# A change to a kernel

A Trainium2 kernel in raw Bass for eight cores. Each change is traced through the code before it is run; then its result is given, and at the end why.

## The inputs

From the reference program:

~~~python
D_MODEL = 1024
BATCH = 1
SEQ = 1024
DEPTH = 1
N_META = 16
HEAD_DIM = 64
CONV_WIDTH = D_MODEL // 4
CONV_HEADS = CONV_WIDTH // HEAD_DIM
CONV_K = 3
POOL_WIDTH = D_MODEL // 4
POOL_WINDOWS = (2, 4, 8, 16)
N_POOL_GROUPS = len(POOL_WINDOWS)
PG = POOL_WIDTH // N_POOL_GROUPS
ATTN_WIDTH = D_MODEL // 2
ATTN_HEADS = ATTN_WIDTH // HEAD_DIM
MIX_WIDTH = CONV_WIDTH + POOL_WIDTH + ATTN_WIDTH
IN_WIDTH = 3 * CONV_WIDTH + POOL_WIDTH + 3 * ATTN_WIDTH
D_FF = 4 * D_MODEL
Q_BLOCK = 128
EPS = 1e-6
SPLITS = (CONV_WIDTH, 2 * CONV_WIDTH, 3 * CONV_WIDTH,
          3 * CONV_WIDTH + POOL_WIDTH,
          3 * CONV_WIDTH + POOL_WIDTH + ATTN_WIDTH,
          3 * CONV_WIDTH + POOL_WIDTH + 2 * ATTN_WIDTH)
kernel_name = "hybrid_conv_pool_stickbreak_trunk"
_drawn_inputs = setup_inputs
def setup_inputs(seed: int = 0) -> dict:
    key = jax.random.key(seed)
    ks = jax.random.split(key, 12)
    f32 = jnp.float32
    nrm = lambda k, s: jax.random.normal(k, s, f32)
    return {
        "x": nrm(ks[0], (BATCH, SEQ, D_MODEL)),
        "meta_tokens": nrm(ks[1], (N_META, D_MODEL)),
        "g_mix": 1.0 + 0.02 * nrm(ks[2], (DEPTH, D_MODEL)),
        "w_in": nrm(ks[3], (DEPTH, D_MODEL, IN_WIDTH)) * D_MODEL ** -0.5,
        "w_conv": nrm(ks[4], (DEPTH, CONV_K, CONV_WIDTH)) * CONV_K ** -0.5,
        "w_pool": nrm(ks[5], (DEPTH, N_POOL_GROUPS, PG, PG)) * PG ** -0.5,
        "pool_scale": 1.0 + 0.02 * nrm(ks[6], (DEPTH, POOL_WIDTH)),
        "w_out": nrm(ks[7], (DEPTH, MIX_WIDTH, D_MODEL)) * MIX_WIDTH ** -0.5,
        "g_mlp": 1.0 + 0.02 * nrm(ks[8], (DEPTH, D_MODEL)),
        "w_up": nrm(ks[9], (DEPTH, D_MODEL, D_FF)) * D_MODEL ** -0.5,
        "w_down": nrm(ks[10], (DEPTH, D_FF, D_MODEL)) * D_FF ** -0.5,
        "g_final": 1.0 + 0.02 * nrm(ks[11], (D_MODEL,)),
    }
def setup_inputs(seed=0):
    import zlib
    import numpy as np
    out = dict(_drawn_inputs(seed))
    spreads = {}
    factors = {'meta_tokens': 2.744,
     'g_mix': 2.988,
     'pool_scale': 31.506,
     'g_mlp': 13.403,
     'g_final': 7.973}
    for name, (base, spread) in spreads.items():
        noise = np.random.default_rng([zlib.crc32(name.encode()), seed]).standard_normal(out[name].shape)
        drawn = base * np.exp(spread * noise) if base else spread * noise
        out[name] = __import__('jax').numpy.asarray(drawn.astype(out[name].dtype))
    for name, factor in factors.items():
        out[name] = (out[name] * factor).astype(out[name].dtype)
    return out
~~~

## The kernel

This version passes the check below. Parts that the changes do not touch are left out, as marked.

~~~python
from contextlib import ExitStack
import concourse.bass as bass
from concourse import mybir
F32 = mybir.dt.float32
F32R = mybir.dt.float32r
BF16 = mybir.dt.bfloat16
ALU = mybir.AluOpType
AXIS = mybir.AxisListType
ACT = mybir.ActivationFunctionType
P = 128
BANK = 512
EPS = 1e-6
CORES = 8
D, SEQ, N_META, D_FF = 1024, 1024, 16, 4096
HD, CONV, POOL, ATTN = 64, 256, 256, 512
WINDOWS = (2, 4, 8, 16)
MASKED = -float(2 ** 40)
KT = D // P
LP = N_META + SEQ
NB = SEQ // P
OWN = P // NB
HALO = 2 * OWN
PAIRS = ATTN // P
PW = 2 * P
Z_BANKS = (2, 3, 4, 7)
Z_RING = len(Z_BANKS)
Y_BANK = 5
OUT_BANKS = (6, 1)
UP_BANKS = (0, 7, 2)
TURN_BANKS = (3, 4)
H_BANKS = (3, 2, 4, 5)
SUM_BANKS = (5, 6)
V_CHUNKS = 4
Q_AT = V_CHUNKS
POOL_AT = Q_AT + PAIRS
K_AT = POOL_AT + 2
CONV_UNITS = [("cc", 0), ("cx", 0), ("cb", 0), ("cc", 1), ("cx", 1), ("cb", 1)]
CONV_AT = K_AT + PAIRS
OUT_AT = CONV_AT + len(CONV_UNITS)
DEEP_AT = OUT_AT + 3
MLP_AT = OUT_AT + KT
FG = D_FF // BANK
MLP = [("up", f, j) for j0 in (0, 2) for f in (0, 1) for j in (j0, j0 + 1)] + [("up", 2, j) for j in range(4)]
# ... lines 44 to 46 left out
CHUNKS = MLP_AT + len(MLP)
CW = 1024
WHOLE_KEYS = 3
K_SPLIT = N_META + P * WHOLE_KEYS
Q_WHOLE = PW - 2 * OWN * WHOLE_KEYS
HEAD_X = 272
HEAD_G = BANK + HEAD_X
HEAD_W = HEAD_G + D // P
ROW_RING = 4
ROW_OWN, ROW_META, ROWS = NB, NB + 1, NB + 2
G_MIX, G_MLP, SCALE, TAPS, NVEC = 0, 8, 16, 18, 24
def chunk_of(kind, f, j):
    return MLP_AT + MLP.index((kind, f, j))
def trunk(nc, head_in, xt, x_rows, vecs, w_pool, g_final, w_all, out):
    cursor = [-(-nc.sbuf_base // 64) * 64]
    def region(size):
        start = cursor[0]
        cursor[0] += -(-size // 32) * 32
        return start
    def at(name, shape, dt, offset):
        return nc.alloc_sbuf_tensor_at(name, shape, dt, offset=offset)
    XT = region(2 * KT * LP * 4)
    VR = region((NB + 1) * ATTN * 4)
    KR = region(2 * PAIRS * LP * 4)
    QR = region(2 * PAIRS * PW * 4)
    AR = region(2 * V_CHUNKS * CW * 4)
    RB = region(LP * 4)
    KF = region(2 * K_SPLIT * 4)
    RING = region(3 * 2 * CW * 4)
    RAW = region(4 * CW * 4)
    HI_LO = 2 * CW * 4
    RING_B = 3
    RING_C = 7
    FEAT = XT + RING_C * HI_LO
    xt_hl = at("xt_hl", [P, 2, KT, LP], F32R, XT)
# ... lines 82 to 86 left out
    KHALF = 2 * LP * 4
    x_pack = at("x_pack", [P, 2, KT, P], F32R, KR + 2 * KHALF)
    META_LO = 32
    x_meta = at("x_meta", [P, KT, META_LO + N_META], F32R, KR)
    v_meta = at("v_meta", [P, ATTN], F32, KR + 2048)
    diag_hi = at("diag_hi", [P, LP], F32R, KR + 4096)
    diag_lo = at("diag_lo", [P, LP], F32R, KR + 4096 + LP * 4)
    k_hl = [at(f"k_hl{p}", [P, 2, K_SPLIT], F32R, KR + p * KHALF) for p in range(PAIRS)]
    k_tail = [at(f"k_tail{p}", [P, LP - K_SPLIT], F32, KR + p * KHALF + 2 * K_SPLIT * 4) for p in range(PAIRS)]
    Q_AT_END = KR + 3 * KHALF + 2 * K_SPLIT * 4 + (LP - K_SPLIT) * 4
    q_tail = at("q_tail", [P, PAIRS, Q_WHOLE], F32, Q_AT_END)
    q_hi = at("q_hi", [P, PAIRS, PW], F32R, QR)
    q_lo = at("q_lo", [P, PAIRS, PW], F32R, QR + PAIRS * PW * 4)
    r_row = at("r_row", [P, LP], F32, RB)
    x_tok = at("x_tok", [P, D], F32, RB)
    kf = at("kf", [P, 2, K_SPLIT], F32, KF)
    ones = at("ones", [P, P], F32, KF)
# ... lines 104 to 112 left out
    later = at("later", [P, 2, 2, PW], F32, o + 20480)
# ... lines 114 to 121 left out
    g_final_b = at("g_final_b", [P, D], F32, o + 24576)
    o_sum = at("o_sum", [P, D], F32, o + 28672)
    h = at("h", [P, D], F32, VR)
    junk = at("junk", [P, D], F32, VR + 4096)
    o_buf = at("o_buf", [P, D], F32, VR + 8192)
    o_gain = at("o_gain", [P, D], F32, VR + 12288)
    o = KR + 2 * KHALF + 2 * KT * P * 4
    un = at("un", [P, NB, HALO], F32, o)
    win_a = at("win_a", [P, NB, HALO], F32, o + 1024)
    win_b = at("win_b", [P, NB, HALO], F32, o + 2048)
    pooled = at("pooled", [P, 2, P], F32, o + 3072)
    o = KR + 3 * CW * 4
    cc = at("cc", [P, NB, OWN + 2], F32, o)
    prod = at("prod", [P, NB, OWN + 2], F32, o + 576)
    r_sq = at("r_sq", [P, NB, OWN + 2], F32, o + 1152)
    conv = at("conv", [P, NB, OWN], F32, o + 1728)
# ... lines 138 to 144 left out
    raw = [at(f"raw{i}", [P, CW], F32, RAW + i * 4096) for i in range(4)]
    raw += [at(f"raw{i}", [P, CW], F32, KR + (i - 4) * 4096) for i in range(4, 7)]
    raw += [at(f"raw{i}", [P, CW], F32, KR + 2 * KHALF + (i - 7) * 4096) for i in range(7, 11)]
    EXTRA = region(3 * CW * 4)
# ... lines 149 to 151 left out
    RING_DEEP = len(ring_deep)
    def const(name, shape, dt):
        n = 1
        for s in shape[1:]:
            n *= s
        return at(name, shape, dt, region(n * (2 if dt == BF16 else 4)))
# ... lines 158 to 163 left out
    mixed = const("mixed", [P, 4, P], F32)
# ... lines 165 to 170 left out
    H_SPLITS = range(MLP_AT, MLP_AT + 6)
    RAW_AT = DEEP_AT + 1
    RAW_RING = (11, 12, 13, 14, 0, 1, 2, 3)
    RAW_DEEP = (4, 5, 6, 11, 12, 13, 14, 0, 1, 2, 7, 8, 9, 10, 3)
    def raw_slot(n):
        if n < POOL_AT:
            return n % 4
        return RAW_RING[(n - POOL_AT) % len(RAW_RING)] if n < RAW_AT else RAW_DEEP[(n - RAW_AT) % len(RAW_DEEP)]
    def raw_before(n):
        return max((i for i in range(n) if raw_slot(i) == raw_slot(n)), default=None)
    def loaded(n):
        return 16 * sum(raw_slot(i) == raw_slot(n) for i in range(n + 1))
    def parts(n):
        if n < V_CHUNKS:
            return tuple(w[:, 2 * n:2 * n + 2, :].rearrange("p k n -> p (k n)") for w in (wv_hi, wv_lo))
        hi, lo = ring_b[n % RING_B] if n < DEEP_AT else ring_deep[(n - DEEP_AT) % RING_DEEP]
        return hi[:], lo[:]
    K_CUTS = [(0, K_SPLIT), (K_SPLIT, 320), (K_SPLIT + 320, 320)]
    ROW_CUTS = [(5, N_META, BANK), (6, N_META + BANK, BANK), (7, 0, N_META)]
    K_UNITS = [("k", p, c) for p in range(PAIRS) for c in range(3)]
    UNITS = [("pool", 0), ("pool", 1)] + K_UNITS[:2] + [("map", 0)] + K_UNITS[2:] + CONV_UNITS
    UNIT_ATTN = UNITS.index(("k", 2, 0))
    UNIT_CONV = UNITS.index(("cc", 0))
    X_PARTS = [(0, 0, HEAD_X), (0, HEAD_X, 256), (0, HEAD_X + 256, LP - HEAD_X - 256)] + [(k, 0, LP) for k in range(1, KT)]
    FIRST = sum(k == 0 for k, _, _ in X_PARTS)
    WARM_STEPS = 10
    def value_raw(k):
        return head[:, 0:ATTN] if k == 0 else raw[k // 2][:, (k % 2) * ATTN:(k % 2 + 1) * ATTN]
    def x_part(i):
        k, c0, w = X_PARTS[i]
        return head[:, ATTN:ATTN + w] if i == 0 else x_raw[:, k, c0:c0 + w]
    def x_gain(k):
        return head[:, HEAD_G + k:HEAD_G + k + 1]
    TILES = [(7, 6, 5), (4,), (3,), (2,), (1,), (0,), (-1,)]
    NT = len(TILES)
    SLOTS = 2 * NT
    WHOLE_FROM = NT
    def first(b):
        return max(b, 0)
    def width(b):
        return PW - 2 * OWN * first(b)
    def rows(b):
        return P if b >= 0 else N_META
    def keys(b):
        return slice(N_META + P * b, N_META + P * (b + 1)) if b >= 0 else slice(0, N_META)
    def offset(t, b):
        return sum(2 * width(i) for i in TILES[t % NT] if i > b)
    def cols(t):
        return sum(2 * width(i) for i in TILES[t % NT])
    def trows(t):
        return rows(TILES[t % NT][-1])
    def piece(view, t, b, a):
        o = offset(t, b) + a * width(b)
        return view[0:rows(b), o:o + width(b)]
    def both(view, t, b):
        o = offset(t, b)
        return view[0:rows(b), o:o + 2 * width(b)].rearrange("p (a n) -> p a n", a=2)
    STEPS = [(u, k) for u in range(UNIT_ATTN, len(UNITS)) for k in range(KT)]
    SHARES = {-1: 12, 0: 12, 1: 12, 2: 12, 3: 8, 4: 8, 5: 8, 6: 8, 7: 8, 8: 8}
    OUT_SLOTS = {0: 10, 1: 11, 2: 12, 3: 13}
    def steps_in(s):
        begin = sum(n for i, n in SHARES.items() if i < s)
        return STEPS[begin:begin + SHARES.get(s, 0)]
    def units_in(s):
        return [u for u, k in steps_in(s) if k == KT - 1]
    def out_in(s):
        return [k for k, i in OUT_SLOTS.items() if i == s]
    def chunk_unit(u):
        kind, i = UNITS[u][:2]
        return {"pool": POOL_AT, "k": K_AT}[kind] + i if kind in ("pool", "k") else CONV_AT + u - UNIT_CONV
    def halved(u):
        return UNITS[u][0] == "k" and UNITS[u][2] == 0
    def k_rank(u):
        return sum(halved(i) for i in range(u))
    def last_unit(n):
        return max(u for u in range(len(UNITS)) if UNITS[u][0] != "map" and chunk_unit(u) == n)
    def splits_after(u):
        return [n for n in range(POOL_AT + RING_B, DEEP_AT) if last_unit(n - RING_B) == u]
    EARLY_SPLITS = {11: (0, 1), 12: (2, 3), 13: (4,)}
    def splits_in(s):
        return ([n for u in units_in(s - 1) for n in splits_after(u)] + [DEEP_AT + i for i in EARLY_SPLITS.get(s, ())])
    SPLITS = list(range(Q_AT, POOL_AT + RING_B)) + [n for u in range(UNIT_ATTN) for n in splits_after(u)]
    SPLITS += [n for s in range(SLOTS) for n in splits_in(s)] + list(range(H_SPLITS[0], CHUNKS))
    assert sorted(SPLITS) == list(range(Q_AT, CHUNKS))
    def split_rank(n):
        return SPLITS.index(n) + 1
    def quarter(i):
        return slice((i % 2) * PW, (i % 2 + 1) * PW)
    AHEAD = 4
    LAST_TURN = chunk_of("up", FG - 1, 3) + AHEAD + 4
    UP_END = {chunk_of("up", f, 3): f for f in range(FG)}
    with ExitStack() as ctx:
        psum = ctx.enter_context(nc.psum_tensor("psum", [P, 8, BANK], F32))
        def sem(name):
            return ctx.enter_context(nc.semaphore(name))
# ... lines 266 to 268 left out
        head_loaded, wv_first_made, packed, zeros_made = sem("head_loaded"), sem("wv_first_made"), sem("packed"), sem("zeros_made")
        raw_loaded = [sem(f"raw_loaded{i}") for i in range(len(raw))]
        wv_hi_done, wv_lo_done = sem("wv_hi_done"), sem("wv_lo_done")
        consts_made, tri_made, dve_step, pool_step = sem("consts_made"), sem("tri_made"), sem("dve_step"), sem("pool_step")
        hi_done, lo_done, out_used, mlp_used = sem("hi_done"), sem("lo_done"), sem("out_used"), sem("mlp_used")
        x_hi_done, x_lo_done, sq_made, sq_zero = sem("x_hi_done"), sem("x_lo_done"), sem("sq_made"), sem("sq_zero")
        row_loaded = [sem(f"row_loaded{i}") for i in range(ROW_RING)]
        ms_ready, sd_ready, diag_made, row_ready, r_ready = (
            sem("ms_ready"), sem("sd_ready"), sem("diag_made"), sem("row_ready"), sem("r_ready"))
        r_tok_made, v_meta_made = sem("r_tok_made"), sem("v_meta_made")
        v_ready, v_saved = sem("v_ready"), sem("v_saved")
        q_part, q_saved, q_turned, q_hi_made, q_lo_made, q_tail_made = (
            sem("q_part"), sem("q_saved"), sem("q_turned"), sem("q_hi_made"), sem("q_lo_made"), sem("q_tail_made"))
        proj_ready, proj_free, k_hi_made, k_lo_made = sem("proj_ready"), sem("proj_free"), sem("k_hi_made"), sem("k_lo_made")
# ... lines 283 to 285 left out
        later_zero, later_added, sp_hi_made = sem("later_zero"), sem("later_added"), sem("sp_hi_made")
# ... lines 287 to 296 left out
        o_made = [sem("o_made0"), sem("o_made1")]
        def used(n):
            if n < POOL_AT:
                return q_part, n - Q_AT + 1
            if n < OUT_AT:
                return proj_ready, last_unit(n) + 1
            if n < MLP_AT - 2:
                return out_used, n - OUT_AT + 1
            if n < MLP_AT:
                return part_ready, 2
            kind, f, j = MLP[n - MLP_AT]
            if kind == "up" and j == 3:
                return up_ready, f + 1
            return mlp_used, sum(MLP[i][0] == "down" or MLP[i][2] < 3 for i in range(n - MLP_AT + 1))
        block = ctx.enter_context(nc.Block())
        @block.sync
        def _(sp_eng):
            def load_chunk(n):
                before = raw_before(n)
                if before is not None and before < V_CHUNKS:
                    sp_eng.wait_ge(wv_lo_done, 2 * before + 2)
                elif before is not None:
                    sp_eng.wait_ge(lo_done, split_rank(before))
                elif raw_slot(n) == 14:
                    sp_eng.wait_ge(v_ready, NB + 1)
                elif 4 <= raw_slot(n) < 11:
                    sp_eng.wait_ge(z_ready, NT if raw_slot(n) < 7 else SLOTS)
                sp_eng.dma_start(raw[raw_slot(n)][:], w_all[n]).then_inc(raw_loaded[raw_slot(n)], 16)
            def load_x(i):
                k, c0, w = X_PARTS[i]
                sp_eng.dma_start(x_raw[:, k, c0:c0 + w], xt[:, k, c0:c0 + w]).then_inc(x_loaded[i], 16)
            def load_row(i):
                if i >= ROW_RING:
                    sp_eng.wait_ge(sq_made, i - ROW_RING + 1)
                n = N_META if i == ROW_META else P
                sp_eng.dma_start(row[i % ROW_RING][0:n, :], x_rows[i, 0:n, :]).then_inc(row_loaded[i % ROW_RING], 16)
            sp_eng.dma_start(head[:], head_in).then_inc(head_loaded, 16)
            for i in range(1, FIRST):
                load_x(i)
            sp_eng.dma_start(raw[0][:, ATTN:CW], w_all[0, :, ATTN:CW]).then_inc(raw_loaded[0], 16)
            sp_eng.wait_ge(head_loaded, 16)
            load_x(FIRST)
            for j in range(1, V_CHUNKS):
                load_chunk(j)
                load_x(FIRST + 2 * j - 1)
                load_x(FIRST + 2 * j)
            sp_eng.dma_start(vec[:], vecs).then_inc(vec_loaded, 16)
            sp_eng.wait_ge(consts_made, 1)
            for g in range(len(WINDOWS)):
                r = (g % 2) * HD
# ... lines 347 to 360 left out
            for n in range(2):
                sp_eng.wait_ge(o_made[n], 1)
                sp_eng.dma_start(out[:, n * BANK:(n + 1) * BANK], o_buf[:, n * BANK:(n + 1) * BANK]).then_inc(stored, 16)
            sp_eng.wait_ge(stored, 32)
        @block.gpsimd
        def _(pool):
            steps = [0]
            def link(ins):
                steps[0] += 1
                ins.then_inc(pool_step, 1)
                pool.wait_ge(pool_step, steps[0])
            nc.gpsimd.memset(pool_w[:], 0.0).then_inc(consts_made, 1)
            link(nc.gpsimd.memset(ones[:], 1.0))
            for eye in (ident, ident_bf):
# ... lines 375 to 381 left out
            link(nc.gpsimd.memset(neg_f[:], -1.0))
            nc.gpsimd.affine_select(out=neg_f[:], in_=neg_f[:], compare_op=ALU.is_gt, fill=0.0, base=1,
                                    pattern=[[-1, P]], channel_multiplier=1).then_inc(consts_made, 1)
            pool.wait_ge(wv_lo_done, 1)
            for q in (q_hi, q_lo):
                nc.gpsimd.memset(q[:].bitcast(F32), 0.0).then_inc(consts_made, 1)
            pool.wait_ge(x_lo_done, len(X_PARTS))
            nc.gpsimd.memset(q_tail[:], 0.0).then_inc(consts_made, 1)
            def split_k(u):
                _, p, c = UNITS[u]
                c0, w = K_CUTS[c]
                pool.wait_ge(k_hi_made, k_rank(u) + 1)
                nc.gpsimd.tensor_tensor(k_hl[p][:, 1, c0:c0 + w], kf[:, k_rank(u) % 2, 0:w], k_hl[p][:, 0, c0:c0 + w].bitcast(F32),
                                        ALU.subtract).then_inc(k_lo_made, 1)
            pool.wait_ge(v_ready, NB + 1)
            nc.gpsimd.memset(later[:], 0.0).then_inc(later_zero, 1)
            for u in range(UNIT_ATTN):
                if halved(u):
                    split_k(u)
            for u in units_in(-1):
                if halved(u):
                    split_k(u)
            def add_later(t):
                g, n = t // NT, t % NT
                for i, b in enumerate(TILES[n]):
# ... lines 407 to 410 left out
                    if i == 0:
                        if t == NT:
                            pool.wait_ge(s_ready, NT)
                            nc.gpsimd.memset(later[:], 0.0).then_inc(later_zero, 1)
                        pool.wait_ge(later_zero, g + 1)
                        pool.wait_ge(sp_made, t + 1)
                        if n:
                            pool.wait_ge(later_added, g * (NT - 1) + n)
                            pool.wait_ge(s_ready, t)
                            pool.wait_ge(l_lo_made, min(t, NT) - 1)
                    else:
                        pool.wait_ge(pool_step, steps[0])
                    old = later[:, n % 2 if i == 0 else (n + 1) % 2, :, o:PW]
                    ins = nc.gpsimd.tensor_tensor(later[:, (n + 1) % 2, :, o:PW], old, src, ALU.add)
# ... lines 425 to 436 left out
        def _(act):
            def split_hi(n):
                act.wait_ge(raw_loaded[raw_slot(n)], loaded(n))
                if n >= DEEP_AT + RING_C:
                    act.wait_ge(*used(n - RING_DEEP))
                elif n >= DEEP_AT:
                    act.wait_ge(proj_ready, len(UNITS))
                elif n >= Q_AT + RING_B:
                    act.wait_ge(*used(n - RING_B))
                nc.scalar.activation(parts(n)[0], raw[raw_slot(n)][:], ACT.Copy).then_inc(hi_done, 1)
            def square(i):
                n = N_META if i == ROW_META else P
                col = 0 if i == ROW_META else i + 1
                act.wait_ge(row_loaded[i % ROW_RING], 16 * (i // ROW_RING + 1))
                act.wait_ge(sq_zero, 1)
                v = row[i % ROW_RING][0:n, :]
                nc.scalar.activation(v, v, ACT.Square, accum_out=r_tok[0:n, col:col + 1]).then_inc(sq_made, 1)
            nc.scalar.preload_act_table_set("sqrt_and_others")
            for k in range(KT):
                if k == 1 or k and k % 2 == 0:
                    act.wait_ge(raw_loaded[raw_slot(k // 2)], loaded(k // 2))
                if k >= 1:
                    nc.scalar.activation(wv_hi[:, k, :], value_raw(k), ACT.Copy).then_inc(wv_hi_done, 1)
                for i, (kk, c0, w) in enumerate(X_PARTS):
                    if kk != k:
                        continue
                    act.wait_ge(head_loaded if i == 0 else x_loaded[i], 16)
                    nc.scalar.activation(xt_hl[:, 0, k, c0:c0 + w], x_part(i), ACT.Copy, scale=x_gain(k)).then_inc(x_hi_done, 1)
            for i in range(ROW_RING):
                square(i)
# ... lines 467 to 476 left out
            def save_v(b, n):
                act.wait_ge(v_ready, n + 1)
                nc.scalar.activation(v_all[:, b + 1, :], psum[:, b, :], ACT.Copy, scale=r_tok[:, b + 1:b + 2]).then_inc(v_saved, 1)
# ... lines 480 to 492 left out
            def k_high(u):
                _, p, c = UNITS[u]
                c0, w = K_CUTS[c]
                act.wait_ge(proj_free, u + 1)
                nc.scalar.activation(k_hl[p][:, 0, c0:c0 + w], kf[:, k_rank(u) % 2, 0:w], ACT.Copy).then_inc(k_hi_made, 1)
            def queries_hi():
                act.wait_ge(q_turned, 1)
                act.wait_ge(consts_made, 11)
                for j in range(2):
                    r = slice(HD * j, HD * (j + 1))
                    nc.scalar.activation(q_tail[r, :, :].rearrange("p a (b t) -> p a b t", t=2 * OWN)[..., j * OWN:(j + 1) * OWN],
                                         psum[r, 4, :].rearrange("p (a b t) -> p a b t", a=PAIRS, b=NB)[:, :, WHOLE_KEYS:, :],
                                         ACT.Copy, scale=HD ** -0.5).then_inc(q_tail_made, 1)
                    nc.scalar.activation(q_hi[r, :, :].rearrange("p a (b t) -> p (a b) t", b=NB)[:, :, j * OWN:(j + 1) * OWN],
                                         psum[r, 4, :].rearrange("p (b t) -> p b t", t=OWN), ACT.Copy,
                                         scale=HD ** -0.5).then_inc(q_hi_made, 1)
# ... lines 509 to 534 left out
            def weights(t):
                act.wait_ge(s_ready, t + 1)
                if t >= 2:
                    act.wait_ge(a_used, t - 1)
                r, w = trows(t), cols(t)
                src, dst = psum[0:r, Z_BANKS[t % Z_RING], 0:w], a_buf[0:r, t % 2, 0:w]
                nc.scalar.activation(dst, src, ACT.Exp).then_inc(a_made, 1)
            def features_hi(g):
                act.wait_ge(a_used, NT * (g + 1))
                if g == 0:
                    act.wait_ge(z_ready, NT)
                else:
                    act.wait_ge(proj_ready, len(UNITS))
                for j in range(2):
                    r = slice(HD * j, HD * (j + 1))
                    dst = feat_attn[g][r, 0].rearrange("p a (b t) -> p (a b) t", b=NB)
                    src = psum[r, Y_BANK, :].rearrange("p (b t) -> p b t", t=2 * OWN)[:, :, j * OWN:(j + 1) * OWN]
                    nc.scalar.activation(dst, src, ACT.Copy).then_inc(y_hi_made, 1)
# ... lines 553 to 566 left out
            def turned_hi(i):
                act.wait_ge(hf_made, i + 1)
                nc.scalar.activation(ht_hi[:, 2 * i:2 * i + 2, :].rearrange("p k t -> p (k t)"), hf[:, i // 2, quarter(i)],
                                     ACT.Copy).then_inc(ht_hi_made, 1)
            def mt_high(f):
                act.wait_ge(m_turned, f + 1)
                if f >= 2:
                    act.wait_ge(*used(chunk_of("down", f - 2, 3)))
                nc.scalar.activation(mt_hi[:, f % 2, :], psum[:, TURN_BANKS[f % 2], :], ACT.Copy).then_inc(mt_hi_made, 1)
# ... lines 576 to 613 left out
        def _(dve):
            steps = [0]
            def link(ins):
                steps[0] += 1
                ins.then_inc(dve_step, 1)
                dve.wait_ge(dve_step, steps[0])
            def split_lo(n):
                hi, lo = parts(n)
                dve.wait_ge(hi_done, split_rank(n))
                nc.vector.tensor_tensor(lo, raw[raw_slot(n)][:], hi.bitcast(F32), ALU.subtract).then_inc(lo_done, 1)
            nc.vector.memset(r_tok[:], 0.0).then_inc(sq_zero, 1)
            nc.vector.memset(zeros_bf[:], 0.0).then_inc(zeros_made, 1)
            dve.wait_ge(head_loaded, 16)
            nc.vector.tensor_copy(wv_hi[:, 0, :], value_raw(0)).then_inc(wv_first_made, 1)
            for k in range(KT):
# ... lines 629 to 633 left out
                for i, (kk, c0, w) in enumerate(X_PARTS):
# ... lines 635 to 637 left out
                    nc.vector.scalar_tensor_tensor(xt_hl[:, 1, k, c0:c0 + w], x_part(i), x_gain(k), xt_hl[:, 0, k, c0:c0 + w].bitcast(F32),
                                                   ALU.mult, ALU.subtract).then_inc(x_lo_done, 1)
            dve.wait_ge(consts_made, 2)
            nc.vector.tensor_scalar(neg_one[:], ones[:], -1.0, None, ALU.mult).then_inc(tri_made, 1)
            nc.vector.tensor_copy(ones_r[:], ones[:])
            dve.wait_ge(x_lo_done, len(X_PARTS))
            for x in range(2):
                src = xt_hl[:, x, :, N_META:LP].rearrange("p k (b t) -> p k b t", t=P)[..., P - OWN:P]
                nc.vector.tensor_copy(x_pack[:, x].rearrange("p k (b t) -> p k b t", t=OWN), src.bitcast(F32)).then_inc(packed, 1)
            for x, c in ((0, slice(0, META_LO)), (1, slice(META_LO, META_LO + N_META))):
                src = xt_hl[:, x, :, 0:c.stop - c.start]
                nc.vector.tensor_copy(x_meta[:, :, c], src.bitcast(F32)).then_inc(packed, 1)
            dve.wait_ge(consts_made, 8)
            nc.vector.tensor_copy(neg_tri[:], neg_f[:]).then_inc(tri_made, 1)
            dve.wait_ge(vec_loaded, 16)
            def own(n):
                return r_row[:, N_META:LP].rearrange("p (b t) -> p b t", t=P)[:, :, P - n:P]
            def unit_psum(u, n):
                return psum[:, u % 2, 0:NB * n].rearrange("p (b t) -> p b t", b=NB)
            split_lo(Q_AT)
            dve.wait_ge(sq_made, ROWS)
            nc.vector.tensor_scalar(r_tok[:], r_tok[:], 1.0 / D, EPS, ALU.mult, ALU.add).then_inc(ms_ready, 1)
            dve.wait_ge(sd_ready, 1)
            nc.vector.reciprocal(r_tok[:], r_tok[:]).then_inc(r_tok_made, 1)
# ... lines 662 to 664 left out
            for r, d in ((r_tok_hi, diag_hi), (r_tok_lo, diag_lo)):
                nc.vector.tensor_tensor(d[:, N_META:LP].rearrange("p (b t) -> p b t", t=P),
                                        r[:, 1:NB + 1].bitcast(F32).unsqueeze(2).broadcast_to([P, NB, P]),
                                        ident[:].unsqueeze(1).broadcast_to([P, NB, P]), ALU.mult).then_inc(diag_made, 1)
                nc.vector.tensor_scalar(d[0:N_META, 0:N_META], ident[0:N_META, 0:N_META], r[0:N_META, 0:1].bitcast(F32), None,
                                        ALU.mult).then_inc(diag_made, 1)
            for n in (Q_AT + 1, Q_AT + 2):
                split_lo(n)
            dve.wait_ge(v_meta_made, 1)
            nc.vector.tensor_tensor(v_meta[0:N_META, :], v_meta[0:N_META, :], psum[0:N_META, 2, :], ALU.add).then_inc(v_meta_made, 1)
            split_lo(Q_AT + 3)
            split_lo(POOL_AT)
# ... lines 677 to 682 left out
            def save_k(u):
                _, p, c = UNITS[u]
                c0, w = K_CUTS[c]
                dve.wait_ge(proj_ready, u + 1)
                if halved(u):
                    if k_rank(u) >= 2:
                        dve.wait_ge(k_lo_made, k_rank(u) - 1)
                    dst = kf[:, k_rank(u) % 2, 0:w]
                else:
                    dst = k_tail[p][:, c0 - K_SPLIT:c0 - K_SPLIT + w]
                nc.vector.tensor_tensor(dst, psum[:, u % 2, 0:w], r_row[:, c0:c0 + w], ALU.mult).then_inc(proj_free, 1)
            def queries_lo():
                for j in range(2):
                    r = slice(HD * j, HD * (j + 1))
                    hi, lo = (q[r, :, :].rearrange("p a (b t) -> p (a b) t", b=NB)[:, :, j * OWN:(j + 1) * OWN]
                              for q in (q_hi, q_lo))
                    dve.wait_ge(q_hi_made, j + 1)
                    nc.vector.scalar_tensor_tensor(lo, psum[r, 4, :].rearrange("p (b t) -> p b t", t=OWN), HD ** -0.5,
                                                   hi.bitcast(F32), ALU.mult, ALU.subtract).then_inc(q_lo_made, 1)
            def mix_pool(u, j):
                link(nc.vector.tensor_tensor(un[:], unit_psum(u, HALO), own(HALO), ALU.mult))
                nc.vector.sem_inc(proj_free, 1)
                H = HALO
# ... lines 706 to 712 left out
                    ins = nc.vector.scalar_tensor_tensor(
                        pooled[r, j, :].rearrange("p (b t) -> p b t", b=NB), sums[r, :, OWN:H], 1.0 / WINDOWS[2 * j + i],
                        un[r, :, OWN:H], ALU.mult, ALU.subtract)
                    link(ins)
                nc.vector.sem_inc(pooled_made, 1)
            def mix_conv(u, kind, j):
                n = OWN if kind == "cb" else OWN + 2
                both = psum[:, u % 2, 0:2 * NB * n].rearrange("p (s b t) -> p b t s", s=2, b=NB)
                if (kind, j) == ("cc", 0):
                    dve.wait_ge(z_ready, NT)
                    link(nc.vector.tensor_tensor(r_sq[:], own(OWN + 2), own(OWN + 2), ALU.mult))
                dst = {"cc": cc, "cx": prod, "cb": mixed[:, j, :].rearrange("p (b t) -> p b t", b=NB)}[kind]
                link(nc.vector.tensor_reduce(dst[:], both, AXIS.X, ALU.add))
                nc.vector.sem_inc(proj_free, 1)
                if kind == "cc":
                    link(nc.vector.tensor_tensor(cc[:], cc[:], r_sq[:], ALU.mult))
                elif kind == "cx":
                    link(nc.vector.tensor_tensor(prod[:], prod[:], cc[:], ALU.mult))
                else:
                    link(nc.vector.tensor_tensor(dst, dst, conv[:], ALU.mult))
            def convolve(j):
                w = [vec[:, TAPS + 3 * j + i:TAPS + 3 * j + i + 1] for i in range(3)]
                link(nc.vector.tensor_scalar(conv[:], prod[:, :, 0:OWN], w[0], None, ALU.mult))
                for i in (1, 2):
                    link(nc.vector.scalar_tensor_tensor(conv[:], prod[:, :, i:i + OWN], w[i], conv[:], ALU.mult, ALU.add))
                link(nc.vector.tensor_tensor(conv[:], conv[:], own(OWN), ALU.mult))
            def save_mixer(u):
                kind, j = UNITS[u]
                dve.wait_ge(proj_ready, u + 1)
                if kind == "map":
                    for j in range(2):
                        link(nc.vector.tensor_scalar(mixed[:, 2 + j, :], psum[:, u % 2, j * P:(j + 1) * P],
                                                     vec[:, SCALE + j:SCALE + j + 1], None, ALU.mult))
                    nc.vector.sem_inc(proj_free, 1)
                elif kind == "pool":
                    mix_pool(u, j)
                else:
                    mix_conv(u, kind, j)
            def split_mixed():
                dve.wait_ge(proj_ready, len(UNITS))
                link(nc.vector.tensor_copy(feat_mixed[:, 0], mixed[:]))
                nc.vector.tensor_tensor(feat_mixed[:, 1], mixed[:], feat_mixed[:, 0].bitcast(F32),
                                        ALU.subtract).then_inc(mixed_split, 1)
# ... lines 756 to 789 left out
            def features_lo(g):
                for j in range(2):
                    r = slice(HD * j, HD * (j + 1))
                    hi = feat_attn[g][r, 0].rearrange("p a (b t) -> p (a b) t", b=NB)
                    lo = feat_attn[g][r, 1].rearrange("p a (b t) -> p (a b) t", b=NB)
                    src = psum[r, Y_BANK, :].rearrange("p (b t) -> p b t", t=2 * OWN)[:, :, j * OWN:(j + 1) * OWN]
                    dve.wait_ge(y_hi_made, 2 * g + j + 1)
                    nc.vector.tensor_tensor(lo, src, hi.bitcast(F32), ALU.subtract).then_inc(y_lo_made, 1)
# ... lines 798 to 816 left out
            def add_h(i):
                c = slice(i * PW, (i + 1) * PW)
                dve.wait_ge(part_ready, i // 2 + 1)
                nc.vector.tensor_tensor(h[:, c], psum[:, OUT_BANKS[i // 2], quarter(i)], x_tok[:, c], ALU.add).then_inc(h_added, 1)
            def gain_h(i):
                g = vec[:, G_MLP + 2 * i:G_MLP + 2 * i + 2].unsqueeze(2).broadcast_to([P, 2, P])
                dve.wait_ge(h_turned, i + 1)
                nc.vector.tensor_tensor(hf[:, i // 2, quarter(i)].rearrange("p (k t) -> p k t", k=2),
                                        psum[:, H_BANKS[i], 0:PW].rearrange("p (k t) -> p k t", k=2), g,
                                        ALU.mult).then_inc(hf_made, 1)
            def turned_lo(i):
                hi = ht_hi[:, 2 * i:2 * i + 2, :].rearrange("p k t -> p (k t)")
                dve.wait_ge(ht_hi_made, i + 1)
                nc.vector.tensor_tensor(ht_lo[:, 2 * i:2 * i + 2, :].rearrange("p k t -> p (k t)"), hf[:, i // 2, quarter(i)],
                                        hi.bitcast(F32), ALU.subtract).then_inc(ht_lo_made, 1)
            def mt_low(f):
                dve.wait_ge(mt_hi_made, f + 1)
                nc.vector.tensor_tensor(mt_lo[:, f % 2, :], psum[:, TURN_BANKS[f % 2], :], mt_hi[:, f % 2, :].bitcast(F32),
                                        ALU.subtract).then_inc(mt_lo_made, 1)
# ... lines 836 to 873 left out
        def _(pe):
            def wait_chunk(n):
                pe.wait_ge(lo_done, split_rank(n))
            def value_step(b, bank, k):
                c, m = keys(b), rows(b)
                for i, (x, w) in enumerate(((0, wv_hi), (0, wv_lo), (1, wv_hi))):
                    ins = nc.tensor.matmul(psum[0:m, bank, :], xt_hl[:, x, k, c], w[:, k, :], start=(k == 0 and i == 0),
                                           stop=(k == KT - 1 and i == 2))
                if k == KT - 1:
                    ins.then_inc(v_ready, 1)
            def row_stats():
                pe.wait_ge(diag_made, 4)
                pe.wait_ge(v_saved, NB)
                for bank, c0, w in ROW_CUTS:
                    n = N_META if w == N_META else P
                    for i, d in enumerate((diag_hi, diag_lo)):
                        ins = nc.tensor.matmul(psum[:, bank, 0:w], ones_r[0:n, :], d[0:n, c0:c0 + w], start=(i == 0), stop=(i == 1))
                ins.then_inc(row_ready, 1)
# ... lines 892 to 912 left out
            def own_columns(x, n):
                return x[..., N_META:LP].rearrange("p s (b t) -> p s b t", t=P)[:, :, :, P - n:P]
            pe.wait_ge(v_saved, 4)
            def queries(j):
                n = Q_AT + j
                wait_chunk(n)
                hi, lo = parts(n)
                for k in (2 * j, 2 * j + 1):
                    c = slice((k % 2) * ATTN, (k % 2 + 1) * ATTN)
                    for i, (x, w) in enumerate(((0, hi), (0, lo), (1, hi))):
                        ins = nc.tensor.matmul(psum[:, 3, :], x_pack[:, x, k, :], w[:, c], start=(k == 0 and i == 0),
                                               stop=(k == KT - 1 and i == 2))
                ins.then_inc(q_part, 1)
            for j in range(PAIRS - 1):
                queries(j)
            row_stats()
            queries(PAIRS - 1)
            def turn_q():
                pe.wait_ge(q_saved, 1)
                pe.wait_ge(v_saved, 5)
                for p in range(PAIRS):
                    ins = nc.tensor.transpose(psum[:, 4, p * P:(p + 1) * P], q_tok[:, p * P:(p + 1) * P], ident[:])
                ins.then_inc(q_turned, 1)
            def project(u, k):
                if UNITS[u][0] == "map":
                    if k == 0:
                        pe.wait_ge(pooled_made, 2)
                        pe.wait_ge(map_loaded, 16 * len(WINDOWS))
                        pe.wait_ge(proj_free, u - 1)
                        for j in range(2):
                            ins = nc.tensor.matmul(psum[:, u % 2, j * P:(j + 1) * P], pool_w[:, j, :], pooled[:, j, :],
                                                   start=True, stop=True, skip_group_check=True)
                        ins.then_inc(proj_ready, 1)
                    return
                kind, n = UNITS[u][0], chunk_unit(u)
                if k == 0:
                    wait_chunk(n)
                    if u >= 2:
                        pe.wait_ge(proj_free, u - 1)
                    else:
                        pe.wait_ge(v_saved, u + 1)
                hi, lo = (w[:, k * P:(k + 1) * P] for w in parts(n))
                if kind == "k":
                    c0, w = K_CUTS[UNITS[u][2]]
                    dst, x_hi, x_lo = psum[:, u % 2, 0:w], xt_hl[:, 0, k, c0:c0 + w], xt_hl[:, 1, k, c0:c0 + w]
                    passes = ((hi, x_hi), (hi, x_lo), (lo, x_hi))
                elif kind == "pool":
                    x = own_columns(xt_hl[:, :, k, :], HALO)
                    dst = psum[:, u % 2, 0:NB * HALO]
                    passes = ((hi, x[:, 0]), (hi, x[:, 1]), (lo, x[:, 0]))
                else:
                    t = OWN if kind == "cb" else OWN + 2
                    x, n_hi = own_columns(xt_hl[:, :, k, :], t), NB * t
                    nc.tensor.matmul(psum[:, u % 2, 0:2 * n_hi], hi, x, start=(k == 0), stop=(k == KT - 1), skip_group_check=True)
                    ins = nc.tensor.matmul(psum[:, u % 2, 0:n_hi], lo, x[:, 0], start=False, stop=(k == KT - 1),
                                           skip_group_check=True)
                    passes = ()
                for i, (w, x) in enumerate(passes):
                    ins = nc.tensor.matmul(dst, w, x, start=(k == 0 and i == 0), stop=(k == KT - 1 and i == len(passes) - 1))
                if k == KT - 1:
                    ins.then_inc(proj_ready, 1)
            def logits(t):
                g, bank = t // NT, Z_BANKS[t % Z_RING]
# ... lines 976 to 1095 left out
            def turn_h(i):
                pe.wait_ge(h_added, i + 1)
                pe.wait_ge(a_made, SLOTS)
                for k in range(2):
                    c = i * PW + k * P
                    ins = nc.tensor.transpose(psum[:, H_BANKS[i], k * P:(k + 1) * P], h[:, c:c + P], ident[:])
                ins.then_inc(h_turned, 1)
            def up(f, j):
                n = chunk_of("up", f, j)
                wait_chunk(n)
                pe.wait_ge(ht_lo_made, j + 1)
                if j == 0 and f >= 3:
                    pe.wait_ge(relu_made, f - 2)
                hi, lo = parts(n)
                for k in range(2):
                    for i, (x, w) in enumerate(((ht_hi, hi), (ht_hi, lo), (ht_lo, hi))):
                        ins = nc.tensor.matmul(psum[:, UP_BANKS[f % 3], :], x[:, 2 * j + k, :], w[:, k * BANK:(k + 1) * BANK],
                                               start=(j == 0 and k == 0 and i == 0), stop=(j == 3 and k == 1 and i == 2))
                ins.then_inc(up_ready if j == 3 else mlp_used, 1)
            def turn_m(f):
                pe.wait_ge(m_squared, f + 1)
                if f >= 2:
                    pe.wait_ge(mt_lo_made, f - 1)
                else:
                    pe.wait_ge(ht_lo_made, 2 * f + 2)
                for k in range(4):
                    ins = nc.tensor.transpose(psum[:, TURN_BANKS[f % 2], k * P:(k + 1) * P], m_buf[:, f % 2, k * P:(k + 1) * P], ident[:])
                ins.then_inc(m_turned, 1)
# ... lines 1124 to 1162 left out
def program(nc):
    def array(name, shape, kind="ExternalInput"):
        return nc.dram_tensor(name, shape, F32, kind=kind).ap()
    trunk(nc, array("head", [P, HEAD_W]), array("xt", [P, KT, LP]), array("x_rows", [ROWS, P, D]), array("vecs", [P, NVEC]),
          array("w_pool", [len(WINDOWS), HD, HD]), array("g_final", [D]), array("w_all", [CHUNKS, P, CW]),
          array("out", [P, D], "ExternalOutput"))
    return nc
# ... lines 1170 to 1173 left out
    def tiles(w):
        return np.asarray(w).reshape(-1, P, w.shape[-1]).transpose(1, 0, 2)
    def flat(w):
        return np.ascontiguousarray(w).reshape(P, CW)
# ... lines 1178 to 1181 left out
    for kind, j in [("pool", 0), ("pool", 1)] + [("k", p) for p in range(PAIRS)] + CONV_UNITS:
        chunks.append(flat(win[:, :, col[kind] + j * P:col[kind] + (j + 1) * P]))
    chunks += [flat(wout[:, k, :]) for k in range(KT)]
    for kind, f, j in MLP:
# ... lines 1186 to 1217 left out
~~~

## The check

Each version is built for the chip and then run in the instruction-level simulator with its race detector on. The run must end, and the outputs must be finite and agree with the reference within bounds. A version can fail by a data race, a semaphore race, a deadlock, NaN or inf, wrong values, a read of memory that it has not written, or a refusal by the build. The simulator fills memory that was never written with NaN and refuses most reads of bytes that still belong to an earlier tile.

## Change 1, to the kernel above

~~~diff
--- before.py
+++ after.py
@@ -93,8 +93,10 @@
     diag_lo = at("diag_lo", [P, LP], F32R, KR + 4096 + LP * 4)
     k_hl = [at(f"k_hl{p}", [P, 2, K_SPLIT], F32R, KR + p * KHALF) for p in range(PAIRS)]
     k_tail = [at(f"k_tail{p}", [P, LP - K_SPLIT], F32, KR + p * KHALF + 2 * K_SPLIT * 4) for p in range(PAIRS)]
-    Q_AT_END = KR + 3 * KHALF + 2 * K_SPLIT * 4 + (LP - K_SPLIT) * 4
-    q_tail = at("q_tail", [P, PAIRS, Q_WHOLE], F32, Q_AT_END)
+    K_END = 2 * K_SPLIT * 4 + (LP - K_SPLIT) * 4
+    q_tail = at("q_tail", [P, PAIRS, Q_WHOLE], F32, KR + 2 * KHALF + K_END)
+    OWN_X = NB * (OWN + 2)
+    x_own = [at("x_own0", [P, KT // 2, OWN_X], F32, KR + 3 * KHALF + K_END), at("x_own1", [P, KT // 2, OWN_X], F32, region(KT // 2 * OWN_X * 4))]
     q_hi = at("q_hi", [P, PAIRS, PW], F32R, QR)
     q_lo = at("q_lo", [P, PAIRS, PW], F32R, QR + PAIRS * PW * 4)
     r_row = at("r_row", [P, LP], F32, RB)
@@ -244,14 +246,18 @@
         return sum(halved(i) for i in range(u))
     def last_unit(n):
         return max(u for u in range(len(UNITS)) if UNITS[u][0] != "map" and chunk_unit(u) == n)
+    def whole(n):
+        return CONV_AT <= n < OUT_AT
+    def ring_turn(n):
+        return n - RING_B - (len(CONV_UNITS) if n >= OUT_AT else 0)
     def splits_after(u):
-        return [n for n in range(POOL_AT + RING_B, DEEP_AT) if last_unit(n - RING_B) == u]
-    EARLY_SPLITS = {11: (0, 1), 12: (2, 3), 13: (4,)}
+        return [n for n in range(POOL_AT + RING_B, CONV_AT) if last_unit(ring_turn(n)) == u]
+    EARLY_SPLITS = {2: (-3,), 3: (-2,), 5: (-1,), 11: (0, 1), 12: (2, 3), 13: (4,)}
     def splits_in(s):
         return ([n for u in units_in(s - 1) for n in splits_after(u)] + [DEEP_AT + i for i in EARLY_SPLITS.get(s, ())])
     SPLITS = list(range(Q_AT, POOL_AT + RING_B)) + [n for u in range(UNIT_ATTN) for n in splits_after(u)]
     SPLITS += [n for s in range(SLOTS) for n in splits_in(s)] + list(range(H_SPLITS[0], CHUNKS))
-    assert sorted(SPLITS) == list(range(Q_AT, CHUNKS))
+    assert sorted(SPLITS) == [n for n in range(Q_AT, CHUNKS) if not whole(n)]
     def split_rank(n):
         return SPLITS.index(n) + 1
     def quarter(i):
@@ -272,6 +278,7 @@
         consts_made, tri_made, dve_step, pool_step = sem("consts_made"), sem("tri_made"), sem("dve_step"), sem("pool_step")
         hi_done, lo_done, out_used, mlp_used = sem("hi_done"), sem("lo_done"), sem("out_used"), sem("mlp_used")
         x_hi_done, x_lo_done, sq_made, sq_zero = sem("x_hi_done"), sem("x_lo_done"), sem("sq_made"), sem("sq_zero")
+        own_made = sem("own_made")
         row_loaded = [sem(f"row_loaded{i}") for i in range(ROW_RING)]
         ms_ready, sd_ready, diag_made, row_ready, r_ready = (
             sem("ms_ready"), sem("sd_ready"), sem("diag_made"), sem("row_ready"), sem("r_ready"))
@@ -315,6 +322,8 @@
                 before = raw_before(n)
                 if before is not None and before < V_CHUNKS:
                     sp_eng.wait_ge(wv_lo_done, 2 * before + 2)
+                elif before is not None and whole(before):
+                    sp_eng.wait_ge(*used(before))
                 elif before is not None:
                     sp_eng.wait_ge(lo_done, split_rank(before))
                 elif raw_slot(n) == 14:
@@ -385,16 +394,16 @@
             pool.wait_ge(wv_lo_done, 1)
             for q in (q_hi, q_lo):
                 nc.gpsimd.memset(q[:].bitcast(F32), 0.0).then_inc(consts_made, 1)
-            pool.wait_ge(x_lo_done, len(X_PARTS))
+            pool.wait_ge(q_part, PAIRS)
             nc.gpsimd.memset(q_tail[:], 0.0).then_inc(consts_made, 1)
+            pool.wait_ge(v_ready, NB + 1)
+            nc.gpsimd.memset(later[:], 0.0).then_inc(later_zero, 1)
             def split_k(u):
                 _, p, c = UNITS[u]
                 c0, w = K_CUTS[c]
                 pool.wait_ge(k_hi_made, k_rank(u) + 1)
                 nc.gpsimd.tensor_tensor(k_hl[p][:, 1, c0:c0 + w], kf[:, k_rank(u) % 2, 0:w], k_hl[p][:, 0, c0:c0 + w].bitcast(F32),
                                         ALU.subtract).then_inc(k_lo_made, 1)
-            pool.wait_ge(v_ready, NB + 1)
-            nc.gpsimd.memset(later[:], 0.0).then_inc(later_zero, 1)
             for u in range(UNIT_ATTN):
                 if halved(u):
                     split_k(u)
@@ -442,7 +451,7 @@
                 elif n >= DEEP_AT:
                     act.wait_ge(proj_ready, len(UNITS))
                 elif n >= Q_AT + RING_B:
-                    act.wait_ge(*used(n - RING_B))
+                    act.wait_ge(*used(ring_turn(n)))
                 nc.scalar.activation(parts(n)[0], raw[raw_slot(n)][:], ACT.Copy).then_inc(hi_done, 1)
             def square(i):
                 n = N_META if i == ROW_META else P
@@ -644,6 +653,10 @@
             for x in range(2):
                 src = xt_hl[:, x, :, N_META:LP].rearrange("p k (b t) -> p k b t", t=P)[..., P - OWN:P]
                 nc.vector.tensor_copy(x_pack[:, x].rearrange("p k (b t) -> p k b t", t=OWN), src.bitcast(F32)).then_inc(packed, 1)
+            for x, src in enumerate((xt_hl[:, :, :KT // 2, N_META:LP], xt_hl[:, :, KT // 2:, N_META:LP])):
+                src = src.bitcast(F32).rearrange("p x k (b t) -> p x k b t", t=P)[..., P - OWN - 2:P]
+                dst = x_own[x][:].rearrange("p k (b t) -> p k b t", t=OWN + 2)
+                nc.vector.tensor_tensor(dst, src[:, 0], src[:, 1], ALU.add).then_inc(own_made, 1)
             for x, c in ((0, slice(0, META_LO)), (1, slice(META_LO, META_LO + N_META))):
                 src = xt_hl[:, x, :, 0:c.stop - c.start]
                 nc.vector.tensor_copy(x_meta[:, :, c], src.bitcast(F32)).then_inc(packed, 1)
@@ -716,20 +729,17 @@
                     link(ins)
                 nc.vector.sem_inc(pooled_made, 1)
             def mix_conv(u, kind, j):
-                n = OWN if kind == "cb" else OWN + 2
-                both = psum[:, u % 2, 0:2 * NB * n].rearrange("p (s b t) -> p b t s", s=2, b=NB)
+                src = unit_psum(u, OWN + 2)
                 if (kind, j) == ("cc", 0):
                     dve.wait_ge(z_ready, NT)
                     link(nc.vector.tensor_tensor(r_sq[:], own(OWN + 2), own(OWN + 2), ALU.mult))
-                dst = {"cc": cc, "cx": prod, "cb": mixed[:, j, :].rearrange("p (b t) -> p b t", b=NB)}[kind]
-                link(nc.vector.tensor_reduce(dst[:], both, AXIS.X, ALU.add))
+                if kind == "cc":
+                    link(nc.vector.tensor_tensor(cc[:], src, r_sq[:], ALU.mult))
+                elif kind == "cx":
+                    link(nc.vector.tensor_tensor(prod[:], src, cc[:], ALU.mult))
+                else:
+                    link(nc.vector.tensor_tensor(mixed[:, j, :].rearrange("p (b t) -> p b t", b=NB), src[:, :, 2:], conv[:], ALU.mult))
                 nc.vector.sem_inc(proj_free, 1)
-                if kind == "cc":
-                    link(nc.vector.tensor_tensor(cc[:], cc[:], r_sq[:], ALU.mult))
-                elif kind == "cx":
-                    link(nc.vector.tensor_tensor(prod[:], prod[:], cc[:], ALU.mult))
-                else:
-                    link(nc.vector.tensor_tensor(dst, dst, conv[:], ALU.mult))
             def convolve(j):
                 w = [vec[:, TAPS + 3 * j + i:TAPS + 3 * j + i + 1] for i in range(3)]
                 link(nc.vector.tensor_scalar(conv[:], prod[:, :, 0:OWN], w[0], None, ALU.mult))
@@ -946,27 +956,30 @@
                     return
                 kind, n = UNITS[u][0], chunk_unit(u)
                 if k == 0:
-                    wait_chunk(n)
+                    if whole(n):
+                        pe.wait_ge(raw_loaded[raw_slot(n)], loaded(n))
+                        pe.wait_ge(own_made, 2)
+                    else:
+                        wait_chunk(n)
                     if u >= 2:
                         pe.wait_ge(proj_free, u - 1)
                     else:
                         pe.wait_ge(v_saved, u + 1)
+                if whole(n):
+                    ins = nc.tensor.matmul(psum[:, u % 2, 0:OWN_X], raw[raw_slot(n)][:, k * P:(k + 1) * P], x_own[k // (KT // 2)][:, k % (KT // 2), :],
+                                           start=(k == 0), stop=(k == KT - 1))
+                    if k == KT - 1:
+                        ins.then_inc(proj_ready, 1)
+                    return
                 hi, lo = (w[:, k * P:(k + 1) * P] for w in parts(n))
                 if kind == "k":
                     c0, w = K_CUTS[UNITS[u][2]]
                     dst, x_hi, x_lo = psum[:, u % 2, 0:w], xt_hl[:, 0, k, c0:c0 + w], xt_hl[:, 1, k, c0:c0 + w]
                     passes = ((hi, x_hi), (hi, x_lo), (lo, x_hi))
-                elif kind == "pool":
+                else:
                     x = own_columns(xt_hl[:, :, k, :], HALO)
                     dst = psum[:, u % 2, 0:NB * HALO]
                     passes = ((hi, x[:, 0]), (hi, x[:, 1]), (lo, x[:, 0]))
-                else:
-                    t = OWN if kind == "cb" else OWN + 2
-                    x, n_hi = own_columns(xt_hl[:, :, k, :], t), NB * t
-                    nc.tensor.matmul(psum[:, u % 2, 0:2 * n_hi], hi, x, start=(k == 0), stop=(k == KT - 1), skip_group_check=True)
-                    ins = nc.tensor.matmul(psum[:, u % 2, 0:n_hi], lo, x[:, 0], start=False, stop=(k == KT - 1),
-                                           skip_group_check=True)
-                    passes = ()
                 for i, (w, x) in enumerate(passes):
                     ins = nc.tensor.matmul(dst, w, x, start=(k == 0 and i == 0), stop=(k == KT - 1 and i == len(passes) - 1))
                 if k == KT - 1:
~~~

### Trace

**1. The hunks in order.**
- Layout: `q_tail` moves from `KR + 3 * KHALF + 5760` to `KR + 2 * KHALF + K_END`. `x_own0` takes the old place and `x_own1` gets a new region of 2304 bytes.
- Splits: conv chunks leave `SPLITS`. `ring_turn` skips six chunks, and `EARLY_SPLITS` gains slots 2, 3 and 5.
- Semaphore `own_made` is added.
- `load_chunk` waits on `used(before)` when the earlier holder of the slot is a conv chunk.
- GpSimd: the `q_tail` memset waits on `q_part` 4 instead of `x_lo_done`. The `later` memset only moves above a function definition.
- ScalarE: `split_hi` uses `ring_turn(n)`.
- VectorE: two adds fill `x_own`. `mix_conv` reads one sum out of PSUM and releases the bank after the multiply.
- TensorE: each conv step becomes one fp32 matmul from `raw` and `x_own`.

**2. Sizes in the KR region.** `K_SPLIT` = 16 + 384 = 400, `LP` = 1040, `KHALF` = 8320 bytes. `K_END` = 3200 + 2560 = 5760. `Q_WHOLE` = 256 - 96 = 160, so `q_tail` has 4 * 160 * 4 = 2560 bytes. Relative to `KR + 2 * KHALF` it now covers 5760 to 8320. `x_own0` has 4 * 144 * 4 = 2304 bytes and covers 14080 to 16384. `k_tail2` ends at 5760, and pair 3's keys cover 8320 to 14080, so the key arrays are clear of both.

**3. Which other views share the new `q_tail`?** `x_pack` has 2 * 8 * 128 * 4 = 8192 bytes and covers 0 to 8192. Its readers are the query matmuls. The last of them does `ins.then_inc(q_part, 1)` for the fourth time, and the memset waits `q_part` 4. `packed` comes earlier than those reads, so this alias is ordered.

The next view starts at `o = KR + 2 * KHALF + 2 * KT * P * 4`, which is 8192. `un` is `[P, NB, HALO]`, 8 * 32 * 4 = 1024 bytes, covering 8192 to 9216. `q_tail` reaches 8320, so 128 bytes per partition are common. They are `un[:, 0, 0:32]` and the last 32 columns of `q_tail[:, 3, :]`, which is block 7 of pair 3. At its old place `q_tail` began at 14080, beyond `pooled`, which ends at 12288, so the overlap is new.

**4. Is the overlap ordered?** `mix_pool` does `link(nc.vector.tensor_tensor(un[:], unit_psum(u, HALO), own(HALO), ALU.mult))` for units 0 and 1, and later reads `un[r, :, OWN:H]`. Before that, `save_mixer` waits only `proj_ready` u + 1. The pool projections are called after `project` is defined, hence after `queries(PAIRS - 1)` on TensorE.

GpSimd's memset of `q_tail` is released by that same last query. From there GpSimd and TensorE → VectorE proceed on separate queues. `proj_ready` carries nothing from GpSimd's memset, and the memset waits on nothing from VectorE. So un's write cannot be ordered before the memset. Only a wait on something that follows the memset can order it after.

The printed candidate is `queries_lo`: it waits `q_hi_made`, and `queries_hi` waits `consts_made` 11 before it writes `q_tail`. Whether VectorE issues `queries_lo` before or after the pool units lies in the left-out lines.
- If the pool units (or the first of them) come first, `un` races with the memset, and with ScalarE's `q_tail` writes unless TensorE's left-out order separates them.
- If `queries_lo` comes first, `un` is written after the query values and destroys pair 3's block 7. Its logits would then read bytes last written as `un`.

No printed order makes both uses safe. The finding stands either way.

**5. Is `x_own` filled before use and kept until the last use?** VectorE writes it after `x_lo_done` reaches `len(X_PARTS)`, so both halves of `xt_hl` exist. The two inputs start on the same partition quadrant. The conv matmul waits `own_made` 2. `raw10` covers 12288 to 16384 and therefore `x_own0`. Its load waits `z_ready` SLOTS = 14, while the conv steps are shared out to slots 3 to 8. `logits` is partly left out, but the last logits belong with later slots, and the Trainium skill's TensorE page says that matmuls complete in program order. No fault appears.

**6. Do the conv matmuls have legal operands and the right sum?** `raw[...]` and `x_own` are both F32 in SBUF. The output is 144 columns, within one bank, with `start` at k = 0 and `stop` at k = 7. `x_own[k // 4][:, k % 4, :]` covers k = 0 to 7 exactly. The hi plus lo sum restores x times gain. `cb` takes `src[:, :, 2:]`, the last 16 of 18 columns, matching the OWN columns. `cc` is now `src * r_sq`, the same product as before.

**7. Are bank and raw slot released in time?** In `mix_conv` the PSUM read is inside a `link`, and `sem_inc(proj_free)` follows its wait, so the read is complete. For raw slots, `used(before)` gives `proj_ready` at `last_unit + 1`, after the chunk's last matmul. TensorE itself waits `raw_loaded`. These close.

**8. Do the ring turns and splits agree?** For `OUT_AT`, `ring_turn` is `CONV_AT - 3` = `K_AT + 1`. Skipping six leaves n % 3 unchanged, so the ring slot is right. The three new splits wait for units 8, 11 and 14. Steps run from unit 9: 48 steps up to slot 2 finish units 9 to 14. Slots 2, 3 and 5 therefore come after their units' shares. `SPLITS` holds `POOL_AT + 3` to `CONV_AT - 1`, then `OUT_AT` onwards, matching the assert.

**9. Weighing.** The only fault found is step 3's 128 shared bytes, and it holds on every schedule. Its form depends on the hidden VectorE order. Projecting the pool units while the queries are saved and turned is the natural filling of that gap, which puts `un` on an unordered path against the GpSimd memset. A race report is therefore the leading forecast. A failure from an overwritten `q_tail` is the alternative.

Verdict before the run: it fails with a data race (chance of passing: 7 in 100).

### Result

The version failed with a data race.

~~~text
RaceCondition: Single-core race (core 0)
WRITE(un_103) without proper synchronization with prior op WRITE(q_tail_71) which is Pool instruction #21, but this WRITE is only synchronized with Pool instructions through #18.
Prior Instruction I-420 :  PL Memset wait:S[q_part]>=4 out=[dt.float32@q_tail_71_set:[[640, 128], [1, 640]]] mode=Const constant=0  update:S[consts_made]++1
Current Instruction I-1189 : DVE TensorTensor wait:S[proj_ready]>=1 out=[dt.float32@un_103_set:[[256, 128], [1, 256]]] in=[dt.float32@psum_set:[[4096, 128], [1, 256]], dt.float32@r_row_76_set+112:[[1040, 128], [128, 8], [1, 32]]] op=AluOpType.mult  update:S[dve_step]++1
~~~

## Trying a fix

Steps 3 and 4 found this: `un_103` and `q_tail_71` share 128 bytes, and VectorE's I-1189, after `proj_ready` 1, knows Pool only through #18, not memset #21. Starting the pool scratch at `KR + 3 * KHALF`, where `q_tail` ends, also clears ScalarE's query writes; a wait would not preserve them.

~~~diff
--- before.py
+++ after.py
@@ -128,5 +128,5 @@
     o_buf = at("o_buf", [P, D], F32, VR + 8192)
     o_gain = at("o_gain", [P, D], F32, VR + 12288)
-    o = KR + 2 * KHALF + 2 * KT * P * 4
+    o = KR + 3 * KHALF
     un = at("un", [P, NB, HALO], F32, o)
     win_a = at("win_a", [P, NB, HALO], F32, o + 1024)
~~~

The scratch moves from 8192 to 8320, so `q_tail` ends where `un` starts. `pooled` now ends at 12416, clear of `x_own0` at 14080. Its larger overlap with pair 3's keys is ordered by later units, and that with `raw10` by `z_ready` SLOTS. No space is added. A left-out view in the extra 128 bytes, or a later race in the new conv path, remains possible but less likely than a pass. Chance of passing: 84 in 100.

The patched version passed the check.

The run confirms that the patched version builds and meets the check; it was not run on a chip. The patch cures the shared bytes and gives up nothing of the change.

The cause says "a wait would not preserve them". That is too wide: a VectorE wait would not, but the memset could wait `pooled_made` 2, and `queries_hi` waits the memset by `consts_made` 11. Whether that wait could be met rests on left-out lines.

## Why change 1 failed

The rule comes from the code's offsets: two views of one hand-laid region must either be disjoint or have every pair of uses of the shared bytes in which one writes ordered, with no value overwritten before its last read. In the first kernel `q_tail` began above the end of `pooled`, so disjoint addresses protected it and no semaphore had to.

A chip could be harmed (not run): the Trainium skill's architecture page says engines run in parallel and that unsynced access to the same memory is a real hazard. A late memset can zero `un` before it is read. An early one leaves `un` values in `q_tail` columns that `queries_hi` does not write, because each half of the partitions writes only its own `OWN` columns.

The trace in hindsight. Step 3 decided it: the 128 shared bytes are right, and step 4 names the very pair reported.

One false clause stands in step 4: the memset "waits on nothing from VectorE". `queries` calls `wait_chunk`, which waits `lo_done` from `split_lo`, so `q_part` carries earlier VectorE work, though none after the `un` write.

The first result settles step 4's open order: `queries_lo` would have carried `consts_made` 11, which counts the memset, so it did not precede I-1189. Steps 4 and 5 leaned on left-out calls for the query, pool and logits order; the patched version's pass shows no fault there. Steps 6 to 8 recount correctly, except that step 8's list of `SPLITS` leaves out its start, `Q_AT` to `POOL_AT + 2`, which the assert also counts.

To carry over. When a buffer is moved inside a hand-laid region, list every other view by byte range, including those with separately computed bases, and check for each new overlap that something orders the conflicting uses, and that in this order each value is read for the last time before the other view's write.
